# A change to a kernel

A Trainium2 kernel in Tile for eight cores. Each change is traced through the code before it is run; then its result is given, and at the end why.

## The inputs

From the reference program:

~~~python
D_MODEL = 1024
BATCH = 1
SEQ = 1024
DEPTH = 1
GRID_W = 64
CTX_LEN = 256
EPS = 1e-6
N_MOD = 6
F_GROUPS = 8
F_GROUP_DIM = 128
F_WIDTH = F_GROUPS * F_GROUP_DIM
SSD_HEADS = 32
SSD_HEAD_DIM = 64
SSD_INNER = SSD_HEADS * SSD_HEAD_DIM
SSD_GROUPS = 4
SSD_HPG = SSD_HEADS // SSD_GROUPS
SSD_STATE = 128
SSD_BC = SSD_GROUPS * SSD_STATE
SSD_CONV = 3
SSD_CHUNK = 128
XBC_WIDTH = SSD_INNER + 2 * SSD_BC
D_FF = 2816
FFN_CONV = 3
IN_WIDTHS = (F_WIDTH, XBC_WIDTH, SSD_INNER, 2 * SSD_HEADS, D_MODEL, D_MODEL)
IN_TOTAL = F_WIDTH + XBC_WIDTH + SSD_INNER + 2 * SSD_HEADS + 2 * D_MODEL
kernel_name = "hybrid_fnet_ssd_convffn_dit_block"
_first_inputs = setup_float32
_narrow_inputs = setup_float32
~~~

The reference program's inputs, by name, type and shape, before any split over the cores:

~~~text
x: bfloat16 [1, 1024, 1024]
c: bfloat16 [1, 1024]
ctx: bfloat16 [1, 256, 1024]
c_ctx: bfloat16 [1024]
w_mod: bfloat16 [1, 1024, 6144]
b_mod: bfloat16 [1, 6144]
norm1_g: bfloat16 [1, 1024]
w_in: bfloat16 [1, 1024, 8256]
conv_ssd_w: bfloat16 [1, 3, 3072]
conv_ssd_b: bfloat16 [1, 3072]
dt_bias: bfloat16 [1, 2, 32]
a_log: bfloat16 [1, 2, 32]
d_skip: bfloat16 [1, 32]
ssd_norm_g: bfloat16 [1, 2048]
w_fa: bfloat16 [1, 1024, 1024]
w_sb: bfloat16 [1, 2048, 1024]
w_o: bfloat16 [1, 1024, 1024]
norm2_g: bfloat16 [1, 1024]
w_up: bfloat16 [1, 1024, 5632]
conv_ffn_w: bfloat16 [1, 3, 3, 5632]
conv_ffn_b: bfloat16 [1, 5632]
w_down: bfloat16 [1, 2816, 1024]
final_g: bfloat16 [1024]
~~~

## The kernel

This version passes the check below. Parts that the changes do not touch are left out, as marked.

~~~python
import contextlib
import numpy as np
import ml_dtypes
import concourse.bass as bass
from concourse import mybir
BF = mybir.dt.bfloat16
F32 = mybir.dt.float32
AF = mybir.ActivationFunctionType
OP = mybir.AluOpType
CH8 = ("core_a", "core_b", "hbm")
GROUPS = [list(range(8))]
EPS = 1e-6
SYNC = mybir.DependencyInfo(mybir.DependencyClass.Sync, mybir.DependencyReason.DATA)
def input_shard_spec():
    return {"d_skip": (None, CH8)}
def _constants():
    i = np.arange(128)
    eye = np.eye(128)
    le = (i[:, None] <= i[None, :]).astype(np.float64)
    ge = (i[:, None] >= i[None, :]).astype(np.float64)
    gt = (i[:, None] > i[None, :]).astype(np.float64)
    lt = (i[:, None] < i[None, :]).astype(np.float64)
    ones = np.ones((128, 128))
# ... lines 24 to 34 left out
OFF_X, OFF_B, OFF_C, OFF_Z, OFF_DT, OFF_G = 1024, 3072, 3584, 4096, 6144, 6208
FT = [(0, 128), (128, 128), (256, 96)]
def kernel(tc, ins, outs):
    nc = tc.nc
    V, A, G, T, SP = nc.vector, nc.scalar, nc.gpsimd, nc.tensor, nc.sync
# ... lines 40 to 44 left out
    pid = nc.partition_id()
    grp = (pid // 2) * 128
    w_in = ins["w_in"][0].rearrange("(t p) c -> p t c", p=128)
    w_up = ins["w_up"][0].rearrange("(t p) c -> p t c", p=128)
    w_mod = ins["w_mod"][0].rearrange("(t p) c -> p t c", p=128)
    with contextlib.ExitStack() as es:
        wp = es.enter_context(tc.tile_pool(name="wp", bufs=1))
        sb = es.enter_context(tc.tile_pool(name="sb", bufs=1))
        ps = es.enter_context(tc.psum_pool(name="ps", bufs=1))
        es1 = es.enter_context(contextlib.ExitStack())
        p1 = es1.enter_context(tc.tile_pool(name="p1", bufs=1))
        def psum(tag="mm", bufs=5, shape=(128, 512), dt=F32):
            return ps.tile(list(shape), dt, tag=tag, bufs=bufs, name=tag)
        def tpsum():
            return psum(shape=(128, 1024), dt=BF)
        def after(inst, prev):
            tc.add_manual_dep(inst.ins, prev.ins.name, SYNC, reason="issue order")
        def gather(dst, src, stream):
            with tc.collective(replica_groups=GROUPS, shared_outs=[dst], sems=1, stream=stream) as cc:
                (recv,) = cc.sems
                inc = cc.remote_dma_broadcast_einops(dst, src, remote_sem=recv, repeat="R p f -> S p R f")
                cc.wait_inc(recv, inc, acquire=[dst])
        def alltoall(dst, src, stream):
            with tc.collective(replica_groups=GROUPS, shared_outs=[dst], sems=1, stream=stream) as cc:
                (recv,) = cc.sems
                inc = cc.remote_dma_broadcast_einops(dst, src, remote_sem=recv, rearrange="R P S F -> S P R F")
                cc.wait_inc(recv, inc, acquire=[dst])
        ne = [0]
        def evict(dst, src):
            ne[0] += 1
            if ne[0] % 2:
                V.tensor_copy(dst, src)
            else:
                A.copy(dst, src)
        def row128(ap):
            return ap.rearrange("(a b) -> a b", b=128)
        rows = sb.tile([26, 128], BF, name="rows")
        rows2 = sb.tile([14, 128], BF, name="rows2")
        wm = wp.tile([128, 8, 768], BF, name="wm", tag="S1")
        wmA, wmB = wm[:, :, 0:256], wm[:, :, 256:768]
        xown = p1.tile([128, 1024], BF, name="xown", tag="fT")
        cown = p1.tile([32, 1024], BF, name="cown", tag="osb")
        eye_t = sb.tile([128, 128], BF, name="eye_t")
        eye = eye_t[:]
        SP.dma_start(out=wmA, in_=w_mod[:, :, bass.ds(pid * 256, 256)])
        A.dma_start(out=rows[0:8, :], in_=row128(ins["c"][0]))
        A.dma_start(out=rows[8:16, :], in_=row128(ins["c_ctx"][:]))
        A.dma_start(out=rows[16:24, :], in_=row128(ins["norm1_g"][0]))
        SP.dma_start(out=rows[24:26, :], in_=row128(ins["b_mod"][0, bass.ds(pid * 256, 256)]))
        SP.dma_start(out=eye_t[:], in_=eye_d[:])
        SP.dma_start(out=xown[:], in_=ins["x"][0, bass.ds(pid * 128, 128), :])
        SP.dma_start(out=cown[:], in_=ins["ctx"][0, bass.ds(pid * 32, 32), :])
        w1 = wp.tile([128, 8, 896], BF, name="w1", tag="S2")
        wdt = wp.tile([128, 8, 2, 4], BF, name="wdt")
        SP.dma_start(out=w1[:, :, 256:384], in_=w_in[:, :, bass.ds(grp + OFF_B, 128)])
        first_w = SP.dma_start(out=w1[:, :, 0:256], in_=w_in[:, :, bass.ds(pid * 256 + OFF_X, 256)])
        cst = sb.tile([128, 7, 128], BF, name="cst")
        le, ge, gt, lt, ones = (cst[:, j, :] for j in range(5))
        dtb = sb.tile([128, 2, 4], BF, name="dtb")
        alog = sb.tile([128, 2, 4], BF, name="alog")
        dsk = sb.tile([128, 2], BF, name="dsk")
        later = []
# ... lines 107 to 109 left out
        SP.dma_start(out=w1[:, :, 384:512], in_=w_in[:, :, bass.ds(grp + OFF_C, 128)])
        SP.dma_start(out=cst[:].rearrange("p a b -> p (a b)"), in_=cst_d[:])
        crow = sb.tile([4, 512], BF, name="crow")
        cw, cb = ins["conv_ssd_w"][0], ins["conv_ssd_b"]
        for lo, n, off in ((0, 256, pid * 256), (256, 128, grp + 2048), (384, 128, grp + 2560)):
            SP.dma_start(out=crow[0:3, lo:lo + n], in_=cw[:, bass.ds(off, n)])
            SP.dma_start(out=crow[3:4, lo:lo + n], in_=cb[:, bass.ds(off, n)])
        with nc.allow_non_contiguous_dma(reason="small parameters"):
            for d in range(2):
                SP.dma_start(out=dtb[:, d, :], in_=ins["dt_bias"][0, d, bass.ds(pid * 4, 4)].partition_broadcast(128))
                SP.dma_start(out=alog[:, d, :], in_=ins["a_log"][0, d, bass.ds(pid * 4, 4)].partition_broadcast(128))
        later.append(SP.dma_start(out=w1[:, :, 640:896], in_=w_in[:, :, bass.ds(pid * 256 + OFF_Z, 256)]))
        later.append(SP.dma_start(out=w1[:, :, 512:640], in_=w_in[:, :, bass.ds(pid * 128, 128)]))
        with nc.allow_non_contiguous_dma(reason="small parameters"):
            for h in range(4):
                SP.dma_start(out=dsk[64 * (h % 2):64 * (h % 2) + 64, h // 2:h // 2 + 1], in_=ins["d_skip"][0, h:h + 1].partition_broadcast(64))
        SP.dma_start(out=rows2[0:8, :], in_=row128(ins["norm2_g"][0]))
        SP.dma_start(out=rows2[8:12, :], in_=row128(ins["b_mod"][0, bass.ds(pid * 512 + 2048, 512)]))
        SP.dma_start(out=rows2[12:14, :], in_=row128(ins["ssd_norm_g"][0, bass.ds(pid * 256, 256)]))
        tab = wp.tile([128, 8, 2, 512], BF, name="tab", tag="S5")
        wg = [wp.tile([128, 4, 2048], BF, name="wg%d" % q, tag="S%d" % (6 + q)) for q in range(2)]
        for q in range(4):
            later.append(SP.dma_start(out=tab[:, 2 * q:2 * q + 2, :, :].rearrange("p a b c -> p (a b c)"), in_=tab_d[:, 2048 * q:2048 * q + 2048]))
        later.append(SP.dma_start(out=wmB, in_=w_mod[:, :, bass.ds(pid * 512 + 2048, 512)]))
        for q in range(2):
            for u in range(2):
                later.append(SP.dma_start(out=wg[q][:, 2 * u:2 * u + 2, :], in_=w_in[:, 4 * q + 2 * u:4 * q + 2 * u + 2, OFF_G:OFF_G + 2048]))
        mhalf = sb.tile([128, 4], F32, name="mhalf")
        G.memset(mhalf[:], -0.5)
        ssq = sb.tile([128, 2], F32, name="ssq")
        G.memset(ssq[:], 1.0)
        pt = tpsum()
        T.transpose(pt[:, 0:26], rows[:, :], eye[0:26, 0:26])
        cols = sb.tile([128, 26], F32, name="cols")
        V.tensor_copy(cols[:], pt[:, 0:26])
        sil = sb.tile([128, 8, 2], BF, name="sil")
        A.activation(sil[:].rearrange("p t v -> p v t"), pt[:, 0:16].rearrange("p (v t) -> p v t", v=2), AF.Silu)
        pm = psum()
        for j in range(2):
            for t in range(8):
                T.matmul(pm[:, 2 * j:2 * j + 2], wmA[:, t, 128 * j:128 * j + 128], sil[:, t, :], start=(t == 0), stop=(t == 7))
        modA = sb.tile([128, 2, 2], F32, name="modA")
# ... lines 152 to 154 left out
        modsA = sb.tile([128, 8, 4], F32, name="modsA")
        gather(modsA[:], modA[:].rearrange("p j v -> p (j v)"), "m")
        mA = modsA[:].rearrange("p r (j v) -> p (r j) v", v=2)
        sc1 = sb.tile([128, 8, 2], F32, name="sc1")
# ... lines 159 to 161 left out
        rst = sb.tile([128, 2], F32, name="rst")
        jx = p1.tile([128, 1024], BF, name="jx", tag="AB")
# ... lines 164 to 169 left out
        ho = sb.tile([128, 2, 4, 160], BF, name="ho")
        hall = wp.tile([128, 2, 8, 4, 160], BF, name="hall", tag="S4")
        hev = []
        for g in range(2):
# ... lines 174 to 178 left out
            for u in range(4):
# ... lines 180 to 183 left out
                else:
                    A.activation(ho[:, g, u, 32:160], pt[:, 128 * u:128 * u + 128], AF.Identity, scale=sc1[:, t, 0:1], bias=sh1[:, t, 0:1])
                    hev.append(A.activation(ho[:, g, u, 0:32], pt2[:, 32 * u:32 * u + 32], AF.Identity, scale=sc1[:, t, 1:2], bias=sh1[:, t, 1:2]))
            gather(hall[:, g].rearrange("p r u f -> p r (u f)"), ho[:, g].rearrange("p u f -> p (u f)"), "h%d" % g)
        for ld in later:
            after(ld, hev[-1])
        def hslice(t, blk):
            v = hall[:, t // 4, :, t % 4, :]
            return v[:, :, 0:32] if blk == 0 else v[:, 4 * blk - 4:4 * blk, 32:160]
        pt = tpsum()
        for t in range(4):
            T.transpose(pt[:, 4 * t:4 * t + 4], crow[:, 128 * t:128 * t + 128], eye[0:4, 0:4])
        ccol = sb.tile([128, 4, 4], F32, name="ccol")
        after(V.tensor_copy(ccol[:].rearrange("p a b -> p (a b)"), pt[:, 0:16]), hev[-1])
        man = es.enter_context(contextlib.ExitStack())
        man.enter_context(tc.manual_schedule(engines={mybir.EngineType.PE, mybir.EngineType.Activation, mybir.EngineType.DVE}))
        xb = p1.tile([128, 4, 1284], BF, name="xb", tag="xb")
        for lo, n in ((0, 1), (257, 2), (1283, 1)):
            G.memset(xb[:, :, lo:lo + n], 0.0)
        xc = p1.tile([128, 4, 1282], BF, name="xc")
        LAT = 258
        def ctok(c):
            o = 128 * c if c < 2 else LAT + 128 * (c - 2)
            return slice(o, o + 128)
        def proj_mm(ti, blk, p, ts):
            n = 256 if blk == 0 else 512
            for t in ts:
                T.matmul(p[:, :n], w1[:, t, 128 * ti:128 * ti + 128], hslice(t, blk), start=(t == 0), stop=(t == 7))
        def proj_ev(ti, blk, p):
            n = 256 if blk == 0 else 512
            lo = 1 if blk == 0 else 259 + 512 * (blk - 1)
            A.copy(xb[:, ti, lo:lo + n], p[:, :n])
        cvs = {}
        def conv(ti):
            cv = p1.tile([128, 1282], BF, tag="cv", bufs=2, name="cv")
            V.tensor_scalar(cv[:], xb[:, ti, 0:1282], ccol[:, ti, 0:1], None, OP.mult)
            for k in (1, 2):
                tp = p1.tile([128, 1282], BF, tag="tp", bufs=2, name="tp")
                V.tensor_scalar(tp[:], xb[:, ti, k:1282 + k], ccol[:, ti, k:k + 1], None, OP.mult)
                V.tensor_tensor(cv[:], cv[:], tp[:], OP.add)
            cvs[ti] = cv
        def silu(ti):
            return A.activation(xc[:, ti, :], cvs[ti][:], AF.Silu, bias=ccol[:, ti, 3:4])
        BLK = (1, 2, 0)
        pp = {(ti, blk): psum("d", 1) if (ti, blk) == (0, 0) else psum() for ti in (2, 0) for blk in BLK}
        for ti in (2, 0):
            for blk in BLK:
                proj_mm(ti, blk, pp[ti, blk], range(4))
        hcd = p1.tile([128, 8, 256], BF, name="hcd", tag="AB")
        for g in range(2):
            for u in range(4):
                V.tensor_copy(hcd[:, 4 * g + u, :].rearrange("p (r f) -> p r f", r=8), hall[:, g, :, u, 0:32])
        pdt = psum("y", 2)
        for c in (2, 3, 4, 5, 6, 7, 8, 9, 0, 1):
            for t in range(8):
                l = hcd[:, t, 128 * c:128 * c + 128] if c < 2 else hall[:, t // 4, c - 2, t % 4, 32:160]
                T.matmul(pdt[:, 8 * c:8 * c + 8], l, wdt[:, t, :, :].rearrange("p a b -> p (a b)"), start=(t == 0), stop=(t == 7))
        dt = sb.tile([128, 10, 8], F32, name="dt")
        V.tensor_tensor(dt[:], pdt[:, 0:80].rearrange("p (c j) -> p c j", c=10),
                        dtb[:].rearrange("p a b -> p (a b)").unsqueeze(1).to_broadcast([128, 10, 8]), OP.add)
        ab = sb.tile([128, 10, 8], F32, name="ab")
        V.scalar_tensor_tensor(ab[:], dt[:], -1.0, dt[:], OP.mult, OP.max)
        A.preload_act_table_set("natural_log_exp_and_others")
        ea = sb.tile([128, 8], F32, name="ea")
        A.activation(ea[:], alog[:].rearrange("p a b -> p (a b)"), AF.Exp)
        A.activation(ab[:], ab[:], AF.Exp, scale=-1.0)
        A.activation(ab[:], ab[:], AF.Ln, bias=1.0)
        V.tensor_scalar(dt[:], dt[:], 0.0, None, OP.max)
        V.tensor_tensor(dt[:], dt[:], ab[:], OP.add)
        la = sb.tile([128, 10, 8], BF, name="la")
        V.scalar_tensor_tensor(la[:], dt[:], -1.0, ea[:].unsqueeze(1).to_broadcast([128, 10, 8]), OP.mult, OP.mult)
        for ti in (2, 0):
            for blk in BLK:
                proj_mm(ti, blk, pp[ti, blk], range(4, 8))
                proj_ev(ti, blk, pp[ti, blk])
        pd = psum("y", 2)
        la2 = la[:].rearrange("p c j -> p (c j)")
        for k, m in enumerate((gt, lt, ones, le, ge)):
            T.matmul(pd[:, 80 * k:80 * k + 80], m, la2, start=True, stop=True)
        dec = sb.tile([128, 5, 10, 8], F32, name="dec")
        A.activation(dec[:].rearrange("p a c j -> p (a c j)"), pd[:, 0:400], AF.Exp)
        L = p1.tile([128, 8, 2, 512], BF, name="L")
        def decay_rhs(lc):
            out_ = []
            for d in range(2):
                rhs = p1.tile([128, 4, 128], BF, tag="rhs", bufs=2, name="rhs")
                (V, G)[d].tensor_tensor(rhs[:], cst[:, d, :].unsqueeze(1).to_broadcast([128, 4, 128]),
                                        la[:, lc + 2, 4 * d:4 * d + 4].unsqueeze(2).to_broadcast([128, 4, 128]), OP.mult)
                out_.append(rhs)
            return out_
        def decay_mm(lc, d, rhs):
            pD = psum("d", 1)
            T.matmul(pD[:], (gt, lt)[d], rhs[:].rearrange("p h l -> p (h l)"), start=True, stop=True)
            A.activation(L[:, lc, d, :], pD[:], AF.Exp)
        rh = decay_rhs(0)
        conv(2)
        dd = sb.tile([128, 10, 8], F32, name="dd")
        V.tensor_tensor(dd[:, :, 0:4], dt[:, :, 0:4], dec[:, 0, :, 0:4], OP.mult)
        V.tensor_tensor(dd[:, :, 4:8], dt[:, :, 4:8], dec[:, 1, :, 4:8], OP.mult)
        ey = sb.tile([128, 10, 8], F32, name="ey")
        V.tensor_copy(ey[:, :, 0:4], dec[:, 3, :, 0:4])
        V.tensor_copy(ey[:, :, 4:8], dec[:, 4, :, 4:8])
        conv(0)
        pq = {}
        for k, blk in enumerate(BLK):
            pq[blk] = psum()
            proj_mm(1, blk, pq[blk], range(8))
            if k == 0:
                for d in range(2):
                    decay_mm(0, d, rh[d])
                silu(2)
                silu(0)
            proj_ev(1, blk, pq[blk])
        conv(1)
        for k, blk in enumerate(BLK):
            p = psum()
            proj_mm(3, blk, p, range(8))
            proj_ev(3, blk, p)
            if k == 0:
                silu(1)
        zs = p1.tile([128, 2, 1024], BF, name="zs")
        mxi = sb.tile([128, 8, 128], BF, name="mxi")
        mxo = sb.tile([128, 8, 128], BF, name="mxo")
        cols2 = sb.tile([128, 14], F32, name="cols2")
        modB = sb.tile([128, 4], F32, name="modB")
        modsB = sb.tile([128, 8, 4], F32, name="modsB")
        gsc = sb.tile([128, 2], F32, name="gsc")
        mB = modsB[:].rearrange("p r j -> p (r j)")
        sh2 = mB[:, 8:16]
        sc2 = sb.tile([128, 8], F32, name="sc2")
        mrow = sb.tile([128, 2, 1024], BF, name="mrow")
        gate = sb.tile([128, 2048], BF, name="gate")
        def zproj(b, ti):
            p = psum()
            for t in range(8):
                T.matmul(p[:], w1[:, t, 640 + 128 * ti:768 + 128 * ti], hslice(t, 1 + b), start=(t == 0), stop=(t == 7))
                yield
            th = p1.tile([128, 512], BF, tag="w1k", bufs=4, name="th")
            A.activation(th[:], p[:], AF.Tanh, scale=0.5)
            V.scalar_tensor_tensor(zs[:, ti, 512 * b:512 * b + 512], th[:], 1.0, p[:], OP.add, OP.mult)
        def fourier():
            fT = p1.tile([128, 1024], BF, name="fT", tag="fT")
            for b in range(2):
                p = psum()
                for t in range(8):
                    T.matmul(p[:], w1[:, t, 512:640], hslice(t, 1 + b), start=(t == 0), stop=(t == 7))
                    yield
                A.copy(fT[:, 512 * b:512 * b + 512], p[:])
            AB = p1.tile([128, 2, 4, 256], BF, name="AB", tag="AB")
            for par in range(2):
                for b2 in range(2):
                    p = psum()
                    for q in range(2):
                        b = 2 * b2 + q
                        T.matmul(p[:, 256 * q:256 * q + 256], fT[:].rearrange("p (i w) -> p w i", w=2)[:, par, 128 * b:128 * b + 128],
                                 cst[:, 5:7, :].rearrange("p a f -> p (a f)"), start=True, stop=True)
                    A.copy(AB[:, par, 2 * b2:2 * b2 + 2, :].rearrange("p b f -> p (b f)"), p[:])
                    yield
            eo = []
            osb = p1.tile([128, 512], F32, name="osb", tag="osb")
            for par in (1, 0):
                p = psum()
                n = 0
                for b in range(4):
                    for w in range(2):
                        T.matmul(p[:], AB[:, par, b, 128 * w:128 * w + 128], tab[:, 4 * par + b, w, :], start=(n == 0), stop=(n == 7))
                        n += 1
                        yield
                if par == 1:
                    A.copy(osb[:], p[:])
            V.tensor_tensor(mxi[:, 0:4, :], p[:].rearrange("p (s f) -> p s f", s=4), osb[:].rearrange("p (s f) -> p s f", s=4), OP.add)
            V.tensor_tensor(mxi[:, 4:8, :], p[:].rearrange("p (s f) -> p s f", s=4), osb[:].rearrange("p (s f) -> p s f", s=4), OP.subtract)
            alltoall(mxo[:], mxi[:], "f")
        def modulationB():
            pt = tpsum()
            T.transpose(pt[:, 0:14], rows2[:, :], eye[0:14, 0:14])
            V.tensor_copy(cols2[:], pt[:, 0:14])
            V.tensor_scalar(gsc[:], cols2[:, 12:14], 0.5, None, OP.mult)
            pm = psum()
            for j in range(4):
                for t in range(8):
                    T.matmul(pm[:, j:j + 1], wmB[:, t, 128 * j:128 * j + 128], sil[:, t, 0:1], start=(t == 0), stop=(t == 7))
                yield
            V.tensor_tensor(modB[:], pm[:, 0:4], cols2[:, 8:12], OP.add)
            gather(modsB[:], modB[:], "m")
        def mod_rows():
            V.tensor_scalar(sc2[:], mB[:, 16:24], 1.0, None, OP.add)
            V.tensor_tensor(sc2[:], sc2[:], cols2[:, 0:8], OP.mult)
            for v, base in ((0, 0), (1, 24)):
                for b in range(2):
                    dg = p1.tile([128, 4, 128], BF, tag="w1k", bufs=4, name="dg")
                    G.tensor_tensor(dg[:], eye.unsqueeze(1).to_broadcast([128, 4, 128]),
                                    mB[:, base + 4 * b:base + 4 * b + 4].unsqueeze(2).to_broadcast([128, 4, 128]), OP.mult)
                    p = psum()
                    T.matmul(p[:], ones, dg[:].rearrange("p a f -> p (a f)"), start=True, stop=True)
                    yield
                    A.copy(mrow[:, v, 512 * b:512 * b + 512], p[:])
        def gates(q):
            p = psum()
            for t in range(8):
                T.matmul(p[:], ho[:, t // 4, t % 4, 32:160], wg[t // 4][:, t % 4, 512 * q:512 * q + 512], start=(t == 0), stop=(t == 7))
                yield
            A.activation(gate[:, 512 * q:512 * q + 512], p[:], AF.Tanh, scale=0.5)
            V.tensor_scalar(gate[:, 512 * q:512 * q + 512], gate[:, 512 * q:512 * q + 512], 0.5, 0.5, OP.mult, OP.add)
        def fillers():
            yield from zproj(0, 0)
            yield from zproj(0, 1)
            yield from fourier()
            yield from modulationB()
            yield from zproj(1, 0)
            yield from zproj(1, 1)
            yield from gates(0)
            yield from gates(1)
            yield from mod_rows()
            yield from gates(2)
            yield from gates(3)
        fl = fillers()
        def fill(n):
            for _ in range(n):
                next(fl, None)
        tok = p1.tile([128, 10, 384], BF, name="tok")
        tc_order = (0, 1, 2, 9, 3, 8, 4, 7, 5, 6)
        def tok_chunk(c):
            pt = tpsum()
            for j in (2, 0, 1):
                T.transpose(pt[:, 128 * j:128 * j + 128], xc[:, j, ctok(c)], eye)
            A.copy(tok[:, c, :], pt[:, 0:384])
        xds = {}
        def make_xd(lc):
            c = lc + 2
            xd = p1.tile([128, 2, 4, 64], BF, tag="xd", bufs=3, name="xd")
            G.tensor_tensor(xd[:], tok[:, c, 0:256].rearrange("p (h q) -> p h q", h=4).unsqueeze(1).to_broadcast([128, 2, 4, 64]),
                            dt[:, c, :].rearrange("p (d h) -> p d h", d=2).unsqueeze(3).to_broadcast([128, 2, 4, 64]), OP.mult)
            xds[lc] = xd
        fill(8)
        for c in tc_order[0:2]:
            tok_chunk(c)
        conv(3)
        Hs = p1.tile([128, 2, 8, 256], BF, name="Hs", tag="xb")
        pch = [psum("y", 2) for _ in range(2)]
        order = (list(range(10)), [1, 0] + list(range(9, 1, -1)))
        xdd = {}
        def make_xdd(i):
            for d in range(2):
                c = order[d][i]
                x_ = p1.tile([128, 4, 64], BF, tag="xdd%d" % d, bufs=2, name="xdd")
                (V, G)[d].tensor_tensor(x_[:], tok[:, c, 0:256].rearrange("p (h q) -> p h q", h=4),
                                        dd[:, c, 4 * d:4 * d + 4].unsqueeze(2).to_broadcast([128, 4, 64]), OP.mult)
                xdd[i, d] = x_
        make_xdd(0)
        rh = None
        for i in range(9):
            ph = [pch[d][:, 256 * (i % 2):256 * (i % 2) + 256] for d in range(2)]
            for d in range(2):
                T.matmul(ph[d], tok[:, order[d][i], 256:384], xdd[i, d][:].rearrange("p h q -> p (h q)"), start=True, stop=(i == 0))
            if i > 0:
                t1s = []
                for d in range(2):
                    t1 = p1.tile([128, 4, 64], BF, tag="t1", bufs=4, name="t1")
                    V.tensor_tensor(t1[:], pch[d][:, 256 * ((i - 1) % 2):256 * ((i - 1) % 2) + 256].rearrange("p (h q) -> p h q", h=4),
                                    dec[:, 2, order[d][i], 4 * d:4 * d + 4].unsqueeze(2).to_broadcast([128, 4, 64]), OP.mult)
                    t1s.append(t1)
            for c in tc_order[2 + 2 * i:4 + 2 * i]:
                tok_chunk(c)
            if i == 1:
                silu(3)
            if i >= 1 and i % 2 == 1:
                rh = decay_rhs((i + 1) // 2)
            if i < 8:
                make_xdd(i + 1)
            fill(3 if i else 2)
            if i > 0:
                for d in range(2):
                    T.matmul(ph[d], eye, t1s[d][:].rearrange("p h q -> p (h q)"), start=False, stop=True)
                for d in range(2):
                    A.copy(Hs[:, d, i - 1, :], ph[d])
            fill(2)
            if i >= 1:
                decay_mm((i + 1) // 2, (i + 1) % 2, rh[(i + 1) % 2])
            if i >= 6:
                make_xd(i - 6)
        ddiag = sb.tile([128, 2, 128], BF, name="ddiag")
        for t in range(2):
            G.tensor_scalar(ddiag[:, t, :], eye, dsk[:, t:t + 1], None, OP.mult)
        ysi = sb.tile([128, 8, 256], BF, name="ysi")
        ssi = sb.tile([128, 8, 1], F32, name="ssi")
        def chunk_a(lc):
            c = lc + 2
            tk = ctok(c)
            psc = psum()
            T.matmul(psc[:, 0:128], xc[:, 2, tk], xc[:, 3, tk], start=True, stop=True)
            Sm = p1.tile([128, 2, 128], BF, tag="Sm", bufs=2, name="Sm")
            V.tensor_tensor(Sm[:], psc[:, 0:128].unsqueeze(1).to_broadcast([128, 2, 128]), cst[:, 0:2, :], OP.mult)
            po = psum()
            for d in range(2):
                T.matmul(po[:, 256 * d:256 * d + 256], xc[:, 3, tk], Hs[:, d, lc if d == 0 else 7 - lc, :], start=True, stop=True)
            Gm = p1.tile([128, 2, 4, 128], BF, tag="cv", bufs=2, name="Gm")
            V.tensor_tensor(Gm[:], L[:, lc].rearrange("p d (h l) -> p d h l", h=4), Sm[:].unsqueeze(2).to_broadcast([128, 2, 4, 128]), OP.mult)
            yo = p1.tile([128, 2, 256], BF, tag="tp", bufs=2, name="yo")
            V.tensor_tensor(yo[:].rearrange("p d (h q) -> p (d h) q", h=4), po[:].rearrange("p (j q) -> p j q", j=8),
                            ey[:, c, :].unsqueeze(2).to_broadcast([128, 8, 64]), OP.mult)
            return Gm, yo
        def chunk_b(lc, py, Gm, yo):
            col = slice(128 * (lc % 4), 128 * (lc % 4) + 128)
            for d in range(2):
                for h in range(4):
                    T.matmul(py[h // 2][64 * (h % 2):64 * (h % 2) + 64, col], xds[lc][:, d, h, :], Gm[:, d, h, :], start=False, stop=False, skip_group_check=True)
                for tt in range(2):
                    T.matmul(py[tt][:, col], yo[:, d, 128 * tt:128 * tt + 128], eye, start=False, stop=(d == 1), skip_group_check=True)
        def half_out(half, py):
            pq = psum()
            sqs = []
            for tt in range(2):
                yz = p1.tile([128, 512], BF, tag="w1k", bufs=4, name="yz")
                V.tensor_tensor(yz[:], py[tt][:], zs[:, tt, 512 * half:512 * half + 512], OP.mult)
                sq = p1.tile([128, 512], BF, tag="w1k", bufs=4, name="sq")
                A.activation(sq[:], yz[:], AF.Square, scale=0.5)
                V.tensor_scalar(ysi[:, 4 * half:4 * half + 4, 128 * tt:128 * tt + 128], yz[:].rearrange("p (s f) -> p s f", s=4), gsc[:, tt:tt + 1], None, OP.mult)
                sqs.append(sq)
            for s in range(4):
                for tt in range(2):
                    T.matmul(pq[:, s:s + 1], sqs[tt][:, 128 * s:128 * s + 128], ones[:, 0:1], start=(tt == 0), stop=(tt == 1))
            V.tensor_copy(ssi[:, 4 * half:4 * half + 4, :], pq[:, 0:4].unsqueeze(2))
        nxt = chunk_a(0)
        for lc in range(8):
            half = lc // 4
            if lc % 4 == 0:
                py = [psum("y", 2) for _ in range(2)]
                for tt in range(2):
                    T.matmul(py[tt][:], ddiag[:, tt, :], xc[:, tt, LAT + 512 * half:LAT + 512 * half + 512], start=True, stop=False, skip_group_check=True)
            cur = nxt
            if lc < 7:
                nxt = chunk_a(lc + 1)
            if lc < 3:
                rh = decay_rhs(lc + 5)
            fill(4)
            chunk_b(lc, py, *cur)
            if lc < 5:
                make_xd(lc + 3)
            if lc < 3:
                for d in range(2):
                    decay_mm(lc + 5, d, rh[d])
            if lc % 4 == 3:
                half_out(half, py)
        fill(200)
        man.close()
        es1.close()
        p2 = es.enter_context(tc.tile_pool(name="p2", bufs=1, reuse_waits="tile"))
        wfa = wp.tile([128, 8, 1024], BF, name="wfa", tag="S4")
        wsb = [wp.tile([128, 8, 1024], BF, name="wsb%d" % q, tag="S%d" % (1 + q)) for q in range(2)]
        wsb_v = ins["w_sb"][0].rearrange("(t p) c -> p t c", p=128)
        wfa_v = ins["w_fa"][0].rearrange("(t p) c -> p t c", p=128)
        for u in range(2):
            SP.dma_start(out=wfa[:, 4 * u:4 * u + 4, :], in_=wfa_v[:, 4 * u:4 * u + 4, :])
# ... lines 538 to 540 left out
        wo = wp.tile([128, 8, 1024], BF, name="wo", tag="S5")
        SP.dma_start(out=wo[:], in_=ins["w_o"][0].rearrange("(t p) c -> p t c", p=128))
        rv = p2.tile([128, 8, 256], BF, name="rv")
        rvs_t = p2.tile([128, 8, 1], F32, name="rvs")
        alltoall(rv[:], ysi[:], "a")
        alltoall(rvs_t[:], ssi[:], "m")
        x_sb = p2.tile([128, 1024], BF, name="x_sb")
        SP.dma_start(out=x_sb[:], in_=ins["x"][0, bass.ds(pid * 128, 128), :])
        frow = p2.tile([10, 704], BF, name="frow")
        fw = ins["conv_ffn_w"][0].rearrange("a b c -> (a b) c")
        for q in range(2):
            SP.dma_start(out=frow[0:9, 352 * q:352 * q + 352], in_=fw[:, bass.ds(pid * 352 + 2816 * q, 352)])
            SP.dma_start(out=frow[9:10, 352 * q:352 * q + 352], in_=ins["conv_ffn_b"][:, bass.ds(pid * 352 + 2816 * q, 352)])
        wup = p2.tile([128, 8, 2, 352], BF, name="wup")
        for q in range(2):
            SP.dma_start(out=wup[:, :, q, :], in_=w_up[:, :, bass.ds(pid * 352 + 2816 * q, 352)])
        fg = p2.tile([128, 1024], BF, name="fg")
        SP.dma_start(out=fg[:], in_=ins["final_g"][:].partition_broadcast(128))
        vv = p2.tile([128, 4], F32, name="vv")
        rvs = rvs_t[:].rearrange("p (g u) k -> p g (u k)", u=2)
        V.tensor_tensor(vv[:], rvs[:, :, 0], rvs[:, :, 1], OP.add)
        V.tensor_scalar(vv[:], vv[:], 1.0 / 512, EPS, OP.mult, OP.add)
        rs = p2.tile([128, 4], F32, name="rs")
        G.tensor_tensor(rs[:], vv[:], mhalf[:], OP.pow)
        mg = p2.tile([128, 1024], BF, name="mg", tag="mgl")
        mgT = p2.tile([128, 8, 128], BF, name="mgT")
        t2s = []
        for b in range(2):
            sl = slice(512 * b, 512 * b + 512)
            pf = psum()
            for t in range(8):
                T.matmul(pf[:], mxo[:, t, :], wfa[:, t, sl], start=(t == 0), stop=(t == 7))
            t2 = p2.tile([128, 512], BF, tag="t2", bufs=2, name="t2")
# ... lines 574 to 576 left out
        for b in range(2):
            sl = slice(512 * b, 512 * b + 512)
            acc = None
            for g in range(4):
# ... lines 581 to 584 left out
                nacc = p2.tile([128, 512], F32, tag="bacc", bufs=2, name="bacc")
# ... lines 586 to 590 left out
            t3 = p2.tile([128, 512], BF, tag="t3", bufs=2, name="t3")
# ... lines 592 to 601 left out
        lat = p2.tile([128, 1024], F32, name="lat")
        s2 = sb.tile([128, 2], F32, name="s2")
        r2 = sb.tile([128, 1], F32, name="r2")
        for b in range(2):
# ... lines 606 to 608 left out
            jk = p2.tile([128, 512], BF, tag="jk", name="jk")
            A.activation(jk[:], lat[:, sl], AF.Square, accum_out=s2[:, b:b + 1])
        def rstd2(s, r):
            V.tensor_tensor(r[:], s[:, 0:1], s[:, 1:2], OP.add)
            V.tensor_scalar(r[:], r[:], 1.0 / 1024, EPS, OP.mult, OP.add)
            G.tensor_tensor(r[:], r[:], mhalf[:, 0:1], OP.pow)
        rstd2(s2, r2)
        l2 = p2.tile([128, 1024], BF, name="l2", tag="mgl")
        h2 = p2.tile([128, 8, 128], BF, name="h2")
        h2a = wp.tile([128, 2, 8, 4, 128], BF, name="h2a", tag="S4")
        for b in range(2):
            sl = slice(512 * b, 512 * b + 512)
            V.tensor_scalar(l2[:, sl], lat[:, sl], r2[:, 0:1], None, OP.mult)
            pt = tpsum()
            for u in range(4):
                t = 4 * b + u
                T.transpose(pt[:, 128 * u:128 * u + 128], l2[:, 128 * t:128 * t + 128], eye)
                if t % 2 == 0:
                    V.tensor_scalar(h2[:, t, :], pt[:, 128 * u:128 * u + 128], sc2[:, t:t + 1], sh2[:, t:t + 1], OP.mult, OP.add)
                else:
                    A.activation(h2[:, t, :], pt[:, 128 * u:128 * u + 128], AF.Identity, scale=sc2[:, t:t + 1], bias=sh2[:, t:t + 1])
            gather(h2a[:, b].rearrange("p r t f -> p r (t f)"), h2[:, 4 * b:4 * b + 4, :].rearrange("p t f -> p (t f)"), "h%d" % b)
        wd_v = ins["w_down"][0].rearrange("(r k) c -> k r c", r=8)
        wdn = []
        for j, (lo, n) in enumerate(FT):
            w = wp.tile([128, 8, 1024], BF, name="wdn%d" % j, tag=("S6", "S7", "S1")[j])
            for u in range(2):
                SP.dma_start(out=w[:n, 4 * u:4 * u + 4, :], in_=wd_v[lo:lo + n, 4 * u:4 * u + 4, :])
            wdn.append(w)
        pt = tpsum()
        for q in range(2):
            for j, (lo, n) in enumerate(FT):
                T.transpose(pt[:n, 10 * (3 * q + j):10 * (3 * q + j) + 10], frow[:, 352 * q + lo:352 * q + lo + n], eye[0:10, 0:10])
        fcol = sb.tile([128, 6, 10], F32, name="fcol")
        for g in range(6):
            n = FT[g % 3][1]
            V.tensor_copy(fcol[:n, g, :], pt[:n, 10 * g:10 * g + 10])
        fdiag = p2.tile([128, 2, 9, 96], BF, name="fdiag")
        for q in range(2):
            for k in range(9):
                G.tensor_scalar(fdiag[:96, q, k, :], eye[:96, :96], fcol[:96, 3 * q + 2, k:k + 1], None, OP.mult)
        img = wp.tile([128, 6, 18, 66], BF, name="img", tag="S2")
# ... lines 651 to 654 left out
        f_in = [p2.tile([128, 8, 128], BF, name="f_in%d" % j) for j in range(3)]
        f_out = [p2.tile([128, 8, 128], BF, name="f_out%d" % j) for j in range(3)]
        G.memset(f_in[2][96:128, :, :], 0.0)
        uc = {}
        for j, (lo, n) in enumerate(FT):
            ups = {(q, b): psum() for q in range(2) for b in range(2)}
            for ts in ((range(4), range(4, 8)) if j == 0 else (range(8),)):
                for (q, b), p in ups.items():
                    for t in ts:
                        T.matmul(p[:n, :], wup[:, t, q, lo:lo + n], h2a[:, t // 4, 4 * b:4 * b + 4, t % 4, :], start=(t == 0), stop=(t == 7))
            for q in range(2):
                g = 3 * q + j
                for b in range(2):
                    p = ups[q, b]
                    A.copy(img[:n, g, 1 + 8 * b:9 + 8 * b, 1:65], p[:n, :].rearrange("p (r w) -> p r w", w=64))
                if j < 2:
                    acc = p2.tile([128, 16, 64], BF, tag="acc", bufs=2, name="acc")
                    for k in range(9):
                        v = img[:, g, k // 3:k // 3 + 16, k % 3:k % 3 + 64]
                        if k == 0:
                            V.tensor_scalar(acc[:], v, fcol[:, g, 0:1], fcol[:, g, 9:10], OP.mult, OP.add)
                            continue
                        tp = p2.tile([128, 16, 64], BF, tag="tp", bufs=3, name="tp")
                        if k % 2:
                            A.activation(tp[:], v, AF.Copy, scale=fcol[:, g, k:k + 1])
                        else:
                            V.tensor_scalar(tp[:], v, fcol[:, g, k:k + 1], None, OP.mult)
                        V.tensor_tensor(acc[:], acc[:], tp[:], OP.add)
                    uc[g] = acc
            if j < 2:
                sg = p2.tile([128, 8, 128], BF, tag="sg", bufs=1, name="sg")
                A.activation(sg[:], uc[j][:].rearrange("p (s a) w -> p s (a w)", a=2), AF.Silu)
                V.tensor_tensor(f_in[j][:], sg[:], uc[3 + j][:].rearrange("p (s a) w -> p s (a w)", a=2), OP.mult)
            else:
                for b in range(2):
# ... lines 690 to 697 left out
                    sg2 = p2.tile([128, 512], BF, tag="sg2", bufs=2, name="sg2")
# ... lines 699 to 702 left out
        fin = p2.tile([128, 1024], BF, name="fin")
        s3 = sb.tile([128, 2], F32, name="s3")
        r3 = sb.tile([128, 1], F32, name="r3")
        pw = [psum("y", 2) for _ in range(2)]
        for j, (lo, n) in enumerate(FT):
# ... lines 708 to 710 left out
        for b in range(2):
            sl = slice(512 * b, 512 * b + 512)
            t4 = p2.tile([128, 512], F32, tag="t4", bufs=2, name="t4")
            V.tensor_tensor(t4[:], pw[b][:], mrow[:, 1, sl], OP.mult)
            V.tensor_tensor(lat[:, sl], t4[:], lat[:, sl], OP.add)
            jk = p2.tile([128, 512], BF, tag="jk", name="jk")
# ... lines 717 to 719 left out
        oall = wp.tile([128, 8, 1024], BF, name="oall", tag="S5")
# ... lines 721 to 725 left out
~~~

## The check

Each version is built for the chip and then run in the instruction-level simulator with its race detector on. The run must end, and the outputs must be finite and agree with the reference within bounds. A version can fail by a data race, a semaphore race, a deadlock, NaN or inf, wrong values, a read of memory that it has not written, or a refusal by the build. The simulator fills memory that was never written with NaN and refuses most reads of bytes that still belong to an earlier tile. Tile gives a tile its slot at its first write; tiles of one tag take their slots in the order in which the code first writes them, while other ready work may be reordered; a deadlock over slots is found when the kernel is built. The race detector takes semaphore waits and drains, with what follows from them, as order. Queue order serves between TensorE's matmuls and transposes, except in the row-tile case below; on another engine it does not order a compute instruction's write after an earlier compute instruction's read, whatever the distance. It also counts as data races, when nothing orders them, two engines on one PSUM bank and 32-partition quadrant, reads included; two matmuls from different row tiles of one tiling mode into one bank and quadrant; and two Pool instructions in which different Q7 cores both read or both write the same 16 partitions, the cores being counted from each operand's start partition. A wait on an engine's compute instruction covers its earlier compute instructions. Most reads of SBUF or PSUM bytes last written under another tensor's name are refused, padding included.

## Change 1, to the kernel above

~~~diff
--- before.py
+++ after.py
@@ -128,12 +128,14 @@
         SP.dma_start(out=rows2[12:14, :], in_=row128(ins["ssd_norm_g"][0, bass.ds(pid * 256, 256)]))
         tab = wp.tile([128, 8, 2, 512], BF, name="tab", tag="S5")
         wg = [wp.tile([128, 4, 2048], BF, name="wg%d" % q, tag="S%d" % (6 + q)) for q in range(2)]
+        later.append(SP.dma_start(out=wmB, in_=w_mod[:, :, bass.ds(pid * 512 + 2048, 512)]))
         for q in range(4):
             later.append(SP.dma_start(out=tab[:, 2 * q:2 * q + 2, :, :].rearrange("p a b c -> p (a b c)"), in_=tab_d[:, 2048 * q:2048 * q + 2048]))
-        later.append(SP.dma_start(out=wmB, in_=w_mod[:, :, bass.ds(pid * 512 + 2048, 512)]))
         for q in range(2):
             for u in range(2):
                 later.append(SP.dma_start(out=wg[q][:, 2 * u:2 * u + 2, :], in_=w_in[:, 4 * q + 2 * u:4 * q + 2 * u + 2, OFF_G:OFF_G + 2048]))
+        man = es.enter_context(contextlib.ExitStack())
+        man.enter_context(tc.manual_schedule(engines={mybir.EngineType.PE, mybir.EngineType.Activation, mybir.EngineType.DVE}))
         mhalf = sb.tile([128, 4], F32, name="mhalf")
         G.memset(mhalf[:], -0.5)
         ssq = sb.tile([128, 2], F32, name="ssq")
@@ -194,9 +196,7 @@
         for t in range(4):
             T.transpose(pt[:, 4 * t:4 * t + 4], crow[:, 128 * t:128 * t + 128], eye[0:4, 0:4])
         ccol = sb.tile([128, 4, 4], F32, name="ccol")
-        after(V.tensor_copy(ccol[:].rearrange("p a b -> p (a b)"), pt[:, 0:16]), hev[-1])
-        man = es.enter_context(contextlib.ExitStack())
-        man.enter_context(tc.manual_schedule(engines={mybir.EngineType.PE, mybir.EngineType.Activation, mybir.EngineType.DVE}))
+        V.tensor_copy(ccol[:].rearrange("p a b -> p (a b)"), pt[:, 0:16])
         xb = p1.tile([128, 4, 1284], BF, name="xb", tag="xb")
         for lo, n in ((0, 1), (257, 2), (1283, 1)):
             G.memset(xb[:, :, lo:lo + n], 0.0)
@@ -243,10 +243,11 @@
                         dtb[:].rearrange("p a b -> p (a b)").unsqueeze(1).to_broadcast([128, 10, 8]), OP.add)
         ab = sb.tile([128, 10, 8], F32, name="ab")
         V.scalar_tensor_tensor(ab[:], dt[:], -1.0, dt[:], OP.mult, OP.max)
-        A.preload_act_table_set("natural_log_exp_and_others")
+        pl = A.preload_act_table_set("natural_log_exp_and_others")
+        after(pl, hev[-1])
         ea = sb.tile([128, 8], F32, name="ea")
-        A.activation(ea[:], alog[:].rearrange("p a b -> p (a b)"), AF.Exp)
-        A.activation(ab[:], ab[:], AF.Exp, scale=-1.0)
+        after(A.activation(ea[:], alog[:].rearrange("p a b -> p (a b)"), AF.Exp), pl)
+        after(A.activation(ab[:], ab[:], AF.Exp, scale=-1.0), pl)
         A.activation(ab[:], ab[:], AF.Ln, bias=1.0)
         V.tensor_scalar(dt[:], dt[:], 0.0, None, OP.max)
         V.tensor_tensor(dt[:], dt[:], ab[:], OP.add)
@@ -261,12 +262,12 @@
         for k, m in enumerate((gt, lt, ones, le, ge)):
             T.matmul(pd[:, 80 * k:80 * k + 80], m, la2, start=True, stop=True)
         dec = sb.tile([128, 5, 10, 8], F32, name="dec")
-        A.activation(dec[:].rearrange("p a c j -> p (a c j)"), pd[:, 0:400], AF.Exp)
+        dec_i = A.activation(dec[:].rearrange("p a c j -> p (a c j)"), pd[:, 0:400], AF.Exp)
         L = p1.tile([128, 8, 2, 512], BF, name="L")
         def decay_rhs(lc):
             out_ = []
             for d in range(2):
-                rhs = p1.tile([128, 4, 128], BF, tag="rhs", bufs=2, name="rhs")
+                rhs = p1.tile([128, 4, 128], BF, tag="rhs", bufs=4, name="rhs")
                 (V, G)[d].tensor_tensor(rhs[:], cst[:, d, :].unsqueeze(1).to_broadcast([128, 4, 128]),
                                         la[:, lc + 2, 4 * d:4 * d + 4].unsqueeze(2).to_broadcast([128, 4, 128]), OP.mult)
                 out_.append(rhs)
@@ -284,22 +285,21 @@
         V.tensor_copy(ey[:, :, 0:4], dec[:, 3, :, 0:4])
         V.tensor_copy(ey[:, :, 4:8], dec[:, 4, :, 4:8])
         conv(0)
-        pq = {}
+        for d in range(2):
+            decay_mm(0, d, rh[d])
         for k, blk in enumerate(BLK):
-            pq[blk] = psum()
-            proj_mm(1, blk, pq[blk], range(8))
+            p = psum()
+            proj_mm(1, blk, p, range(8))
+            proj_ev(1, blk, p)
             if k == 0:
-                for d in range(2):
-                    decay_mm(0, d, rh[d])
                 silu(2)
-                silu(0)
-            proj_ev(1, blk, pq[blk])
         conv(1)
+        silu(0)
         for k, blk in enumerate(BLK):
             p = psum()
             proj_mm(3, blk, p, range(8))
             proj_ev(3, blk, p)
-            if k == 0:
+            if k == 1:
                 silu(1)
         zs = p1.tile([128, 2, 1024], BF, name="zs")
         mxi = sb.tile([128, 8, 128], BF, name="mxi")
@@ -386,12 +386,11 @@
             A.activation(gate[:, 512 * q:512 * q + 512], p[:], AF.Tanh, scale=0.5)
             V.tensor_scalar(gate[:, 512 * q:512 * q + 512], gate[:, 512 * q:512 * q + 512], 0.5, 0.5, OP.mult, OP.add)
         def fillers():
-            yield from zproj(0, 0)
-            yield from zproj(0, 1)
+            for b in range(2):
+                for ti in range(2):
+                    yield from zproj(b, ti)
+            yield from modulationB()
             yield from fourier()
-            yield from modulationB()
-            yield from zproj(1, 0)
-            yield from zproj(1, 1)
             yield from gates(0)
             yield from gates(1)
             yield from mod_rows()
@@ -407,18 +406,20 @@
             pt = tpsum()
             for j in (2, 0, 1):
                 T.transpose(pt[:, 128 * j:128 * j + 128], xc[:, j, ctok(c)], eye)
-            A.copy(tok[:, c, :], pt[:, 0:384])
+            if c < 2:
+                A.copy(tok[:, c, :], pt[:, 0:384])
+            else:
+                V.tensor_copy(tok[:, c, :], pt[:, 0:384])
         xds = {}
         def make_xd(lc):
             c = lc + 2
-            xd = p1.tile([128, 2, 4, 64], BF, tag="xd", bufs=3, name="xd")
+            xd = p1.tile([128, 2, 4, 64], BF, tag="xd", bufs=2, name="xd")
             G.tensor_tensor(xd[:], tok[:, c, 0:256].rearrange("p (h q) -> p h q", h=4).unsqueeze(1).to_broadcast([128, 2, 4, 64]),
                             dt[:, c, :].rearrange("p (d h) -> p d h", d=2).unsqueeze(3).to_broadcast([128, 2, 4, 64]), OP.mult)
             xds[lc] = xd
         fill(8)
         for c in tc_order[0:2]:
             tok_chunk(c)
-        conv(3)
         Hs = p1.tile([128, 2, 8, 256], BF, name="Hs", tag="xb")
         pch = [psum("y", 2) for _ in range(2)]
         order = (list(range(10)), [1, 0] + list(range(9, 1, -1)))
@@ -431,7 +432,8 @@
                                         dd[:, c, 4 * d:4 * d + 4].unsqueeze(2).to_broadcast([128, 4, 64]), OP.mult)
                 xdd[i, d] = x_
         make_xdd(0)
-        rh = None
+        conv(3)
+        silu(3)
         for i in range(9):
             ph = [pch[d][:, 256 * (i % 2):256 * (i % 2) + 256] for d in range(2)]
             for d in range(2):
@@ -445,26 +447,27 @@
                     t1s.append(t1)
             for c in tc_order[2 + 2 * i:4 + 2 * i]:
                 tok_chunk(c)
-            if i == 1:
-                silu(3)
-            if i >= 1 and i % 2 == 1:
-                rh = decay_rhs((i + 1) // 2)
             if i < 8:
                 make_xdd(i + 1)
-            fill(3 if i else 2)
+            if 1 <= i < 8:
+                decay_mm(i, 0, rh[0])
+            fill(3 if i else 6)
             if i > 0:
                 for d in range(2):
                     T.matmul(ph[d], eye, t1s[d][:].rearrange("p h q -> p (h q)"), start=False, stop=True)
                 for d in range(2):
                     A.copy(Hs[:, d, i - 1, :], ph[d])
+            if 1 <= i < 8:
+                decay_mm(i, 1, rh[1])
+            if i < 7:
+                rh = decay_rhs(i + 1)
             fill(2)
-            if i >= 1:
-                decay_mm((i + 1) // 2, (i + 1) % 2, rh[(i + 1) % 2])
-            if i >= 6:
-                make_xd(i - 6)
+            if i >= 7:
+                make_xd(i - 7)
         ddiag = sb.tile([128, 2, 128], BF, name="ddiag")
         for t in range(2):
-            G.tensor_scalar(ddiag[:, t, :], eye, dsk[:, t:t + 1], None, OP.mult)
+            dg_i = G.tensor_scalar(ddiag[:, t, :], eye, dsk[:, t:t + 1], None, OP.mult)
+            after(dg_i, dec_i)
         ysi = sb.tile([128, 8, 256], BF, name="ysi")
         ssi = sb.tile([128, 8, 1], F32, name="ssi")
         def chunk_a(lc):
@@ -491,18 +494,21 @@
                 for tt in range(2):
                     T.matmul(py[tt][:, col], yo[:, d, 128 * tt:128 * tt + 128], eye, start=False, stop=(d == 1), skip_group_check=True)
         def half_out(half, py):
-            pq = psum()
             sqs = []
             for tt in range(2):
                 yz = p1.tile([128, 512], BF, tag="w1k", bufs=4, name="yz")
                 V.tensor_tensor(yz[:], py[tt][:], zs[:, tt, 512 * half:512 * half + 512], OP.mult)
                 sq = p1.tile([128, 512], BF, tag="w1k", bufs=4, name="sq")
                 A.activation(sq[:], yz[:], AF.Square, scale=0.5)
-                V.tensor_scalar(ysi[:, 4 * half:4 * half + 4, 128 * tt:128 * tt + 128], yz[:].rearrange("p (s f) -> p s f", s=4), gsc[:, tt:tt + 1], None, OP.mult)
-                sqs.append(sq)
+                sqs.append((yz, sq))
+            for tt in range(2):
+                V.tensor_scalar(ysi[:, 4 * half:4 * half + 4, 128 * tt:128 * tt + 128], sqs[tt][0][:].rearrange("p (s f) -> p s f", s=4), gsc[:, tt:tt + 1], None, OP.mult)
+            return sqs
+        def half_sum(half, sqs):
+            pq = psum()
             for s in range(4):
                 for tt in range(2):
-                    T.matmul(pq[:, s:s + 1], sqs[tt][:, 128 * s:128 * s + 128], ones[:, 0:1], start=(tt == 0), stop=(tt == 1))
+                    T.matmul(pq[:, s:s + 1], sqs[tt][1][:, 128 * s:128 * s + 128], ones[:, 0:1], start=(tt == 0), stop=(tt == 1))
             V.tensor_copy(ssi[:, 4 * half:4 * half + 4, :], pq[:, 0:4].unsqueeze(2))
         nxt = chunk_a(0)
         for lc in range(8):
@@ -514,17 +520,16 @@
             cur = nxt
             if lc < 7:
                 nxt = chunk_a(lc + 1)
-            if lc < 3:
-                rh = decay_rhs(lc + 5)
-            fill(4)
+            fill(3)
             chunk_b(lc, py, *cur)
-            if lc < 5:
-                make_xd(lc + 3)
-            if lc < 3:
-                for d in range(2):
-                    decay_mm(lc + 5, d, rh[d])
-            if lc % 4 == 3:
-                half_out(half, py)
+            if lc < 6:
+                make_xd(lc + 2)
+            if lc == 3:
+                sqs = half_out(0, py)
+                fill(5)
+            if lc == 5:
+                half_sum(0, sqs)
+        half_sum(1, half_out(1, py))
         fill(200)
         man.close()
         es1.close()
@@ -545,7 +550,7 @@
         alltoall(rv[:], ysi[:], "a")
         alltoall(rvs_t[:], ssi[:], "m")
         x_sb = p2.tile([128, 1024], BF, name="x_sb")
-        SP.dma_start(out=x_sb[:], in_=ins["x"][0, bass.ds(pid * 128, 128), :])
+        gated = [SP.dma_start(out=x_sb[:], in_=ins["x"][0, bass.ds(pid * 128, 128), :])]
         frow = p2.tile([10, 704], BF, name="frow")
         fw = ins["conv_ffn_w"][0].rearrange("a b c -> (a b) c")
         for q in range(2):
@@ -553,12 +558,14 @@
             SP.dma_start(out=frow[9:10, 352 * q:352 * q + 352], in_=ins["conv_ffn_b"][:, bass.ds(pid * 352 + 2816 * q, 352)])
         wup = p2.tile([128, 8, 2, 352], BF, name="wup")
         for q in range(2):
-            SP.dma_start(out=wup[:, :, q, :], in_=w_up[:, :, bass.ds(pid * 352 + 2816 * q, 352)])
+            gated.append(SP.dma_start(out=wup[:, :, q, :], in_=w_up[:, :, bass.ds(pid * 352 + 2816 * q, 352)]))
         fg = p2.tile([128, 1024], BF, name="fg")
-        SP.dma_start(out=fg[:], in_=ins["final_g"][:].partition_broadcast(128))
+        gated.append(SP.dma_start(out=fg[:], in_=ins["final_g"][:].partition_broadcast(128)))
         vv = p2.tile([128, 4], F32, name="vv")
         rvs = rvs_t[:].rearrange("p (g u) k -> p g (u k)", u=2)
-        V.tensor_tensor(vv[:], rvs[:, :, 0], rvs[:, :, 1], OP.add)
+        vv_i = V.tensor_tensor(vv[:], rvs[:, :, 0], rvs[:, :, 1], OP.add)
+        for ld in gated:
+            after(ld, vv_i)
         V.tensor_scalar(vv[:], vv[:], 1.0 / 512, EPS, OP.mult, OP.add)
         rs = p2.tile([128, 4], F32, name="rs")
         G.tensor_tensor(rs[:], vv[:], mhalf[:], OP.pow)
@@ -629,11 +636,15 @@
                     A.activation(h2[:, t, :], pt[:, 128 * u:128 * u + 128], AF.Identity, scale=sc2[:, t:t + 1], bias=sh2[:, t:t + 1])
             gather(h2a[:, b].rearrange("p r t f -> p r (t f)"), h2[:, 4 * b:4 * b + 4, :].rearrange("p t f -> p (t f)"), "h%d" % b)
         wd_v = ins["w_down"][0].rearrange("(r k) c -> k r c", r=8)
-        wdn = []
+        wdn, late = [], []
         for j, (lo, n) in enumerate(FT):
             w = wp.tile([128, 8, 1024], BF, name="wdn%d" % j, tag=("S6", "S7", "S1")[j])
             for u in range(2):
-                SP.dma_start(out=w[:n, 4 * u:4 * u + 4, :], in_=wd_v[lo:lo + n, 4 * u:4 * u + 4, :])
+                ld = SP.dma_start(out=w[:n, 4 * u:4 * u + 4, :], in_=wd_v[lo:lo + n, 4 * u:4 * u + 4, :])
+                if j == 0:
+                    after(ld, vv_i)
+                else:
+                    late.append(ld)
             wdn.append(w)
         pt = tpsum()
         for q in range(2):
@@ -666,7 +677,9 @@
                 g = 3 * q + j
                 for b in range(2):
                     p = ups[q, b]
-                    A.copy(img[:n, g, 1 + 8 * b:9 + 8 * b, 1:65], p[:n, :].rearrange("p (r w) -> p r w", w=64))
+                    im_i = A.copy(img[:n, g, 1 + 8 * b:9 + 8 * b, 1:65], p[:n, :].rearrange("p (r w) -> p r w", w=64))
+                    while late:
+                        after(late.pop(), im_i)
                 if j < 2:
                     acc = p2.tile([128, 16, 64], BF, tag="acc", bufs=2, name="acc")
                     for k in range(9):
~~~

### Trace

1. Hunks in order.
 - wmB load issued ahead of tab; `manual_schedule` opens before mhalf instead of after ccol (PE, ACT, DVE).
 - ccol copy loses its `after(..., hev[-1])`.
 - Preload gets an edge to hev[-1], two Exp get edges to `pl`.
 - `dec_i` named; rhs bufs 2→4.
 - decay_mm(0) ahead of ti=1; silu(2), silu(0), silu(1) moved.
 - Fillers: four zproj, modulationB, fourier.
 - tok evictions c>=2 on V; xd bufs 3→2.
 - conv(3), silu(3) before the state loop; decay pair per trip; make_xd(i-7); ddiag after dec_i.
 - half_out split (w1k, mm), called at lc=3 and the end; half_sum at lc=5.
 - x_sb, wup, fg and wdn0 loads after vv_i; wdn1 and wdn2 loads after the first img copy.

2. Early manual region. Can program order on PE, ACT and DVE lock? Each consumer is traced after its producer: rows transpose, cols copy, sil, pm, gather, then the g loop, crow transposes, ccol. The mm tile of each is evicted before five more are wanted. Parts of this region are left out, and no guess is made at them. The lost ccol edge was only an ordering aid; the data edge from pt remains.

3. Are the five mm tiles of pp safe? ti=2 takes three, ti=0 takes blk 1 and 2, and (0,0) takes "d". Until `proj_ev(ti, blk, pp[ti, blk])` only pdt is wanted, from "y". Closed.

4. Do the new edges on the preload make a cycle? `pl` follows hev[-1] on ACT in program order, and the two Exp follow `pl`. Forward only. That `preload_act_table_set` returns an object with `.ins` is not visible; the other builders do so. It stays as builder risk.

5. decay_mm(0) needs "d", held by pp[0,0] until proj_ev(0,0), traced earlier. rh comes from decay_rhs(0), before conv(2). In the loop: i=0 has no decay_mm and ends with `rh = decay_rhs(i + 1)`, i.e. 1; i=1 does d=0 and d=1 of chunk 1, then makes 2; i=6 makes 7; i=7 consumes 7; i=8 nothing. L has all of 0..7 before chunk_a(0). The removed `rh = None` is not missed, since the first use is at i=1.

6. cv has two slots. conv(2) takes one and conv(0) the other. conv(1) needs silu(2), traced at k=0 before it and needing only conv(2). conv(3) needs silu(0), which is right after conv(1) in trace. Gm of chunk_a(0) and (1) need silu(1) (k=1 of ti=3) and silu(3), both earlier. Every release lies before its taker in program order on ACT and DVE.

7. conv(3) now follows make_xdd(0). make_xdd(0) reads tok of order[0][0]=0 and order[1][0]=1; those chunks were made just before, by `A.copy` since c<2. Their transposes need xc of ti 2, 0, 1, all silu'd. Hs shares tag "xb": its first write, `A.copy(Hs[:, d, i - 1, :]...)` at i=1, needs conv(3)'s reads of xb done, and these are before the loop. Closed.

8. State loop on V. At i=1, t1 reads pch (the half of i=0), then tok 3 and 8, then make_xdd(2) reading chunks 2 and 9 made at i=0. The last tok trip is i=3 (5, 6). At i=8 there is no make_xdd. PE waits at the eye matmul for t1, which precedes it on V. pch is shared by V and ACT reads and PE writes, in one tile, so same-bank pairs of different engines are serialised by tracking. V reading bf16 from PSUM is legal: the Trainium skill's PSUM page allows reads of any dtype at an element multiple.

9. xd with two slots: make_xd(0) at i=7, (1) at i=8, then chunk_b(0) before make_xd(2), ..., lc=5 makes 7. Slot 0 is freed by the chunk_b(0) matmuls, earlier on PE. Pool is not bound to trace order, yet tags are first written in code order. Closed.

10. Does w1k lock between half_out(0) and half_sum(0)? half_out takes all four slots and sq0, sq1 live until lc=5. A dg or th first written between would have only the two yz slots, since those of sq0 and sq1 are released later on PE. Yields: zproj 1–32, modulationB 33–36, fourier 37–72, gates(0) 73–80, gates(1) 81–88, mod_rows 89–92. Consumed: fill(8) gives 8; i=0 gives 16; eight trips of 5 give 56; lc 0..3 give 68; half_out(0); fill(5) gives 73; lc=4 gives 76; lc=5 gives 79; half_sum(0). Calls 69–79 are fourier and gates(0), with no w1k tile. lc=7 ends at 85, and half_sum(1) runs before `fill(200)` reaches mod_rows at 89. No lock.

11. Readers of the moved fillers: gsc is written in modulationB at call 33 and zs's last piece the same call, both before half_out(0). rows2, wmB and sil are written before. AB's slot needs hcd free, whose last reads are the pdt matmuls. modsB is read only in mod_rows. Collective order "m" before "f" is the same on all cores, and within "m" it is unchanged.

12. An open filler p takes one mm bank; psc, po, tok pt or pq at most three more. Five suffice.

13. Space, in bytes per partition. wp: five tags at 16384, S4 20480, wdt 128 = 102528. sb with 32-byte padding: about 27520 (sh1 taken as a tile). p1: fT 2048, osb 2048, AB 4096, xb 10272, xc 10272, cv and tp 10368, L 16384, rhs 4096, zs 4096, w1k 4096, tok 7680, xd 2048, xdd 2048, t1 2048, Sm 1024 = 82624. Sum 212672 against about 212,800. It fits by under 200 on the printed lines; unseen tiles could change it. Net growth is 1024 (rhs +2048, xd −1024).

14. Gated loads. x_sb, wup and fg are traced before vv_i but wait for it; vv_i reads only rvs_t, from the alltoall. SP is outside the manual set, and the passing `later` loads wait on a later-traced hev in the same way, so the form is accepted. frow and wfa are not gated. late: `im_i` needs wup and h2a only, never wdn1 or wdn2; their tags S7 and S1 have no later tile whose write im_i awaits. `late` empties at the first copy. ddiag after dec_i is forward only.

15. Forecast. No certain fault appears. Left as risks are the narrow space margin and the preload's return value. The riskiest reuse is w1k holding sq0/sq1 until lc=5, closed by `fill(3)` keeping the count at 79, short of mod_rows at 89. A pass is expected.

Verdict before the run: it passes the check (chance of passing: 79 in 100).

### Result

The version passed the check.

## Why change 1 passed

A near version read memory that it had not written, or went out of bounds:

~~~text
concourse.bass_interp.WorkerFailure: Worker process crashed during simulation: 1 (exit code 1), 2 (exit code 1), 3 (exit code 1), 4 (exit code 1), 5 (exit code 1), 6 (exit code 1), 7 (exit code 1), 8 (exit code 1)
Worker 1 raised RuntimeError: Attempt to read data for sbuf tensor gsc_560 (id: 62) accessed memory that's uninitialized
(The other workers' errors are in this exception's `raised`, and on stderr.)
~~~

From that version to this one:

~~~diff
--- before.py
+++ after.py
@@ -129,7 +129,7 @@
         tab = wp.tile([128, 8, 2, 512], BF, name="tab", tag="S5")
         wg = [wp.tile([128, 4, 2048], BF, name="wg%d" % q, tag="S%d" % (6 + q)) for q in range(2)]
+        later.append(SP.dma_start(out=wmB, in_=w_mod[:, :, bass.ds(pid * 512 + 2048, 512)]))
         for q in range(4):
             later.append(SP.dma_start(out=tab[:, 2 * q:2 * q + 2, :, :].rearrange("p a b c -> p (a b c)"), in_=tab_d[:, 2048 * q:2048 * q + 2048]))
-        later.append(SP.dma_start(out=wmB, in_=w_mod[:, :, bass.ds(pid * 512 + 2048, 512)]))
         for q in range(2):
             for u in range(2):
@@ -390,6 +390,6 @@
                 for ti in range(2):
                     yield from zproj(b, ti)
+            yield from modulationB()
             yield from fourier()
-            yield from modulationB()
             yield from gates(0)
             yield from gates(1)
~~~

The weak place is `gsc`. `half_out(0, py)` reads it at lc == 3 in the `V.tensor_scalar(ysi[...]...)` lines, while its only write, `V.tensor_scalar(gsc[:], cols2[:, 12:14], 0.5, None, OP.mult)`, sits in the filler `modulationB()`. Tile derives dependencies from the order in which code issues accesses, so a read issued before the write does not wait for it.

Calls to the generator before `half_out(0, py)`: `fill(8)` 8; trip i=0, 6 + 2, total 16; eight trips of 5, total 56; lc 0 to 3 at 3 each, total 68. Four `zproj` take 32, `fourier` 36 (16 + 4 + 16), `modulationB` 4.

Here `yield from modulationB()` precedes `yield from fourier()`, so `gsc` is written in call 33, with 35 calls to spare.

In the near version `fourier` came first and filled calls 33 to 68. The write fell in call 69, one too late, and the message names `gsc_560` as read uninitialized. The order of those two lines is what cures it.

The kernel before the change was protected too: there `half_out` also ran at lc == 3, but `modulationB` came after two `zproj` and `fourier`, with its first call at 53.

On a chip. No chip run of this version is shown, and a pass in the simulator leaves that open.

The trace in hindsight. The forecast was right. Step 11 decided it: it places `gsc` in call 33, before `half_out(0)`, using step 10's count of 68 calls. Both recount correctly, as do the 79 calls before `half_sum(0)`.

One clause is false: step 11 says that `modsB` is read only in `mod_rows`, but `sh2 = mB[:, 8:16]` is a view of it, which the `h2` evictions read. They come after `fill(200)` has run the remaining fillers, so the forecast does not suffer. 

Step 2 rested on left-out lines. Step 4 guessed that the preload returns an object with `.ins`. Step 13 took `sh1` as a tile and could not see unprinted ones. The pass settles the doubts of steps 4 and 13: the build accepted the edge and found the space.

To carry over. When work is issued from a generator by counted `fill` calls and a consumer is moved or the fillers are reordered, count the calls made before each read and compare that with the call that issues the first write.
